# A change to a kernel

A Trainium2 kernel in raw Bass. Each change is traced through the code before it is run; then its result is given, and at the end why.

## The inputs

From the reference program:

~~~python
D_MODEL = 1024
BATCH = 1
SEQ = 256
DEPTH = 2
NORM_EPS = 1e-6
GLA_HEADS = 4
GLA_DV = D_MODEL // 8
GLA_DK = GLA_DV // 2
GLA_LOWRANK = 16
GLA_TAU = 16.0
GLA_CHUNK = 64
NSA_HEADS = 8
NSA_KV_GROUPS = 2
NSA_HEAD_DIM = D_MODEL // 16
CMP_BLOCK = 32
CMP_STRIDE = 16
CMP_HIDDEN = 4 * NSA_HEAD_DIM
SEL_BLOCK = 64
N_SELECT = 8
WINDOW = 512
Q_BLOCK = 128
D_INNER = 2 * D_MODEL
SSM_HEAD_DIM = 64
SSM_HEADS = D_INNER // SSM_HEAD_DIM
SSM_GROUPS = 4
SSM_STATE = 128
CONV_K = 4
SSM_CHUNK = 64
CONV_CH = D_INNER + 2 * SSM_GROUPS * SSM_STATE
FFN_DENSE = ((8 * D_MODEL // 3 + 127) // 128) * 128
N_EXPERTS = 8
TOP_K = 2
FFN_EXPERT = 7 * D_MODEL // 2
N_EVEN = (DEPTH + 1) // 2
N_ODD = DEPTH // 2
HYB_SPLITS = (GLA_HEADS * GLA_DK, GLA_HEADS * GLA_DK, GLA_HEADS * GLA_DV, GLA_LOWRANK, GLA_HEADS * GLA_DV,
              NSA_HEADS * NSA_HEAD_DIM, 6 * NSA_KV_GROUPS * NSA_HEAD_DIM, 3 * NSA_HEADS)
HYB_IN = sum(HYB_SPLITS)
SSM_SPLITS = (D_INNER, CONV_CH, SSM_HEADS)
def setup_inputs(seed=0):
    out = dict(first_inputs(seed))
    for name, value in second_inputs(seed + 1).items():
        if name != "x":
            out[name + "_2"] = value
    return out
def setup_inputs(seed=0):
    import zlib
    import numpy as np
    out = dict(_drawn_inputs(seed))
    spreads = {}
    factors = {'gla_gk_bias': 5.784,
     'gla_out_norm': 2.71,
     'nsa_cmp_pe': 5.432,
     'dense_mod_b': 3.024,
     'ssm_conv_b': 5.208,
     'ssm_d': 3.36,
     'moe_mod_b': 2.785,
     'norm1_g_2': 3.643,
     'ev_conv_b_2': 8.0,
     'ev_ln_g_2': 7.684,
     'ev_ln_b_2': 8.0,
     'ev_lq1_2': 6.696,
     'ev_lk1_2': 8.0,
     'ev_lq2_2': 8.0,
     'ev_lk2_2': 8.0,
     'ev_subln_g_2': 6.443,
     'od_hy_short_b_2': 8.0,
     'od_hy_b1_2': 8.0,
     'od_hy_freq1_2': 8.0,
     'od_hy_b2_2': 8.0,
     'od_hy_freq2_2': 8.0,
     'od_dn_alog_f_2': 8.0,
     'od_dn_dtb_f_2': 6.907,
     'od_dn_dtb_b_2': 3.666,
     'od_dn_norm_g_2': 8.0}
    for name, (base, spread) in spreads.items():
        noise = np.random.default_rng([zlib.crc32(name.encode()), seed]).standard_normal(out[name].shape)
        drawn = base * np.exp(spread * noise) if base else spread * noise
        out[name] = jnp.asarray(drawn.astype(out[name].dtype))
    for name, factor in factors.items():
        out[name] = (out[name] * factor).astype(out[name].dtype)
    return out
~~~

## The kernel

This version passes the check below. Parts that the changes do not touch are left out, as marked.

~~~python
from contextlib import ExitStack
import concourse.bass as bass
from concourse import mybir
import numpy as np
F32 = mybir.dt.float32
F32R = mybir.dt.float32r
U32 = mybir.dt.uint32
I32 = mybir.dt.int32
ALU = mybir.AluOpType
ACT = mybir.ActivationFunctionType
AX = mybir.AxisListType
MUL, ADD, SUB, MAX, MIN = ALU.mult, ALU.add, ALU.subtract, ALU.max, ALU.min
# ... lines 13 to 57 left out
        self.ap, self.name, self.before = ap, name, before
class Counts:
# ... lines 60 to 70 left out
    def take(self, *name, keep=False):
        while self.turn % 8 in self.kept.values():
            self.turn += 1
        i = self.turn % 8
        self.turn += 1
        b = Bank(self.banks[i], name, self.held_by[i])
        self.held_by[i] = name
        self.bank_of[name] = self.banks[i]
        if keep:
            self.kept[name] = i
        return b
    def forget(self):
        self.held_by = [h if i in self.kept.values() else None for i, h in enumerate(self.held_by)]
    def drop(self, *name):
        self.kept.pop(name)
# ... lines 86 to 89 left out
    def bank(self, *name):
        return self.bank_of[name]
class Signals:
# ... lines 93 to 99 left out
    def wait_ge(self, *name):
        if not self.c.counting:
            self._wait(*self.c.value[name])
        return self
    def wait_emptied(self, bank):
        if not self.c.counting and bank.before is not None:
            for one in self.c.emptied.get(bank.before, ()):
                self._wait(*one)
        return self
# ... lines 109 to 112 left out
    def done(self, *name, empties=None, frees=()):
        sem = name[0].split(".")[0] + "_" + WHO[self.who]
        self.n[sem] = self.n.get(sem, 0) + 1
        self.mine = (sem, self.n[sem])
        if self.c.counting:
            assert len(name) == 1 or name not in self.c.value, name
            assert self.c.signaller.setdefault(name[0], self.who) == self.who, name
            self.c.value[name] = self.mine
            if empties is not None:
                self.c.emptied.setdefault(empties, []).append(self.mine)
            for i in frees:
                self.c.freed.setdefault(i, []).append(self.mine)
        return self.c.sem(sem), 1
    def wait_freed(self, slot):
        if not self.c.counting:
            for one in self.c.freed[slot]:
                self._wait(*one)
# ... lines 130 to 179 left out
        self.sums = [(v, 14 * v + i, t) for v, k in enumerate(groups) for i in range(14) for t in range(k)]
# ... lines 181 to 310 left out
    def take(self, allowed, tag, key):
        place = min(allowed, key=lambda x: (self.key[x], x))
        before = self.holds.get(place)
        self.key[place], self.holds[place] = key, tag
        self.count[place] = self.count.get(place, 0) + 1
        return place, self.count[place], before
def program(nc, W, CS, SM, XIN, OUT):
    with ExitStack() as ctx:
# ... lines 319 to 337 left out
        counts = Counts(nc, ctx, banks)
# ... lines 339 to 376 left out
        def sm(name, a=0, b=None, p=(0, 128)):
            o, k = so[name]
            return sml[p[0]:p[1], o + a:o + (k if b is None else b)]
# ... lines 380 to 382 left out
        ident, ones, eps, one = cs("ident"), cs("ones"), cs("eps"), cs("ones", 0, 1)
        def mm(g, out, pairs, first=True, final=True, loose=False):
            n = len(pairs)
            for i, (l, r) in enumerate(pairs):
                kw = {"start": first and i == 0, "stop": final and i == n - 1}
                if loose:
                    kw["skip_group_check"] = True
                ins = g.matmul(out, l, r, **kw)
            return ins
# ... lines 392 to 413 left out
        def mod_pe(g, s):
            bank = {}
            def step(name, slots, j):
# ... lines 417 to 426 left out
                def sums():
# ... lines 428 to 434 left out
                def products(into):
# ... lines 436 to 439 left out
                    thin(g, into.ap[:, 256:512], rows, lambda k: by8(i)[:, k, :]).then_inc(*s.done("mod.thin", n + 1, frees=(i,)))
# ... lines 441 to 498 left out
        def sums_pe(g, s, x, tiles, wait):
            b = counts.take(x + ".sums")
            s.wait_emptied(b)
            for k, row in enumerate(tiles):
                wait(k)
                for i, (t, q) in enumerate(row):
                    ins = mm(g, b.ap[:, t:t + 1], [(q, one)], first=k == 0 and i == 0, final=k == len(tiles) - 1 and i == len(row) - 1, loose=True)
            ins.then_inc(*s.done(x + ".sums"))
        def table_act(g, s):
            g.activation(RT[:, 0:1], eps, ACT.Sqrt).then_inc(*s.done("table"))
        def root_act(g, s, x, at, n, rows):
            s.wait_ge(x + ".sums")
            g.activation(RT[:, at:at + n], counts.bank(x + ".sums")[:, 0:n], ACT.Sqrt, bias=eps, scale=1.0 / rows).then_inc(
                *s.done(x + ".root", empties=(x + ".sums",)))
        def rstd_dve(g, s, x, at, n):
            s.wait_ge(x + ".root")
            g.reciprocal(RT[:, at:at + n], RT[:, at:at + n]).then_inc(*s.done(x + ".rstd"))
# ... lines 516 to 567 left out
        def norm_dve(g, s, x, dst, weight, pair=None, M=None, shift_at=0, halves=(0,), between=None, first=None):
            for h in halves:
# ... lines 570 to 573 left out
                g.reciprocal(RN[:, c], RN[:, c]).then_inc(*s.done("norm.rstd", x, h))
# ... lines 575 to 604 left out
        def down_slot(g, s, x, name, i, n, acc, rhs, ready, load=True, free=True):
# ... lines 606 to 619 left out
            ins.then_inc(*s.done("down", x, i, frees=(sl,) if free else ()))
# ... lines 621 to 636 left out
        class Splits:
# ... lines 638 to 662 left out
            def make_dve(self, g, s, n):
                while self.made < n:
                    i = self.made
                    src, wait, sl = self.get(*self.names[i])
                    hi, lo = self.pair(i)
                    wait(s)
                    if i >= self.parts:
                        s.wait_ge(self.x + ".used", i - self.parts)
                    s.wait_ge(self.x + ".hi", i)
                    g.tensor_tensor(lo, src, hi.bitcast(F32), SUB).then_inc(*s.done(self.x + ".lo", i, frees=sl))
                    self.made += 1
        class InPlace(Splits):
# ... lines 675 to 679 left out
            def make_act(self, g, s, n):
                while self.made < n:
# ... lines 682 to 684 left out
                    for one in self.hi(i)[1]:
                        s.wait_ge(*one)
                    g.activation(self.pair(i)[0], src, ACT.Copy).then_inc(*s.done(self.x + ".hi", i))
                    self.made += 1
            def make_dve(self, g, s, n):
                while self.made < n:
                    i = self.made
                    src, wait, _ = self.get(*self.names[i])
                    high, low = self.pair(i)
                    wait(s)
                    s.wait_ge(self.x + ".hi", i)
                    g.tensor_tensor(low, src, high.bitcast(F32), SUB).then_inc(*s.done(self.x + ".lo", i))
                    self.made += 1
# ... lines 698 to 716 left out
        def softplus(g, s, act_done, x, u, z, q):
            s.wait_ge(*act_done)
            g.tensor_scalar(z, u, 2.0, None, ADD).then_inc(*s.done("plus"))
            s.own().reciprocal(z, z).then_inc(*s.done("plus"))
# ... lines 721 to 780 left out
        def hybrid_pe(g, s, bg):
# ... lines 782 to 787 left out
            def rows(u):
# ... lines 789 to 791 left out
                ins.then_inc(*s.done("hy.in", u, frees=(i,)))
            def tokens(u):
# ... lines 794 to 796 left out
                ins.then_inc(*s.done("hy.in", u, frees=(i,)))
            def keys_values(u):
# ... lines 799 to 802 left out
                ins.then_inc(*s.done("hy.in", u, frees=(i,)))
# ... lines 804 to 814 left out
            def compressed(j):
# ... lines 816 to 824 left out
                ins.then_inc(*s.done("hy.cmp_ps", j, frees=two))
# ... lines 826 to 867 left out
            thin(g, b.ap[:, 256:512], by8(i)[:, :, 32:64], lambda k: HT[:, k, 0:256]).then_inc(*s.done("hy.in", HY_LOW, frees=(i,)))
# ... lines 869 to 964 left out
            sums_pe(g, s, "hy.rms", [[(t, hy.sq[:, t * 128:t * 128 + 128]) for t in range(8)]], lambda k: s.wait_ge("hy.sq"))
# ... lines 966 to 983 left out
        def hybrid_act(g, s):
# ... lines 985 to 1016 left out
            s.own().activation(hy.t1, hy.t1, ACT.Ln, bias=one).then_inc(*s.done("hy.t1", 2))
# ... lines 1018 to 1073 left out
        def hybrid_dve(g, s, bg):
# ... lines 1075 to 1102 left out
            for k in range(2):
                s.wait_ge("hy.gk")
                g.tensor_scalar(hy.la[:, k, :], counts.bank("hy.gk")[:, k * 256:k * 256 + 256], sm("gk_bias", k, k + 1), None, ADD).then_inc(
# ... lines 1106 to 1175 left out
            def normalize(qt):
# ... lines 1177 to 1182 left out
                s.own().reciprocal(hy.su[qt], hy.su[qt]).then_inc(*s.done("hy.nm"))
# ... lines 1184 to 1195 left out
            for i in range(2):
                o2 = hy.oA[:, 2 * i:2 * i + 2, :].rearrange("p h t -> p (h t)")
                s.wait_ge("hy.rms.wide", i)
                g.scalar_tensor_tensor(out=o2, in0=o2, scalar=sm("gla_norm"), in1=counts.bank("hy.rms.wide", i)[:, :], op0=MUL, op1=MUL).then_inc(
# ... lines 1200 to 1355 left out
        def mamba_pe(g, s, bg):
            def project(n):
# ... lines 1358 to 1363 left out
                ins.then_inc(*s.done("ma.in", n, frees=(i,)))
                bg.go(ssm_steps(n))
            w = InPlace("ma", ma.names, split_hi, split_used, from_ring)
            def project3(n):
# ... lines 1368 to 1371 left out
                ins.then_inc(*s.done("ma.in", n, frees=(slot("ssm_in", n),)))
                bg.go(ssm_steps(n))
            def down_split(i, acc):
# ... lines 1375 to 1383 left out
                ins.then_inc(*s.done("ma.used", i + 6, frees=(slot("ssm_out", i),)))
# ... lines 1385 to 1414 left out
            def sums(q):
# ... lines 1416 to 1419 left out
                for k in range(4):
                    s.wait_ge("ma.sq", 4 * q + k)
                    for t in range(2):
                        c = 2 * (q % 3) + t
                        ins = mm(g, sums_bank[0].ap[:, c:c + 1], [(ma.sq[:, 4 * (q % 2) + k, t * 128:t * 128 + 128], one)],
                                 first=q in (0, 3) and k == 0 and t == 0, final=k == 3 and t == 1, loose=True)
                ins.then_inc(*(s.done("ma.sums", q) if q < 2 else s.done("ma.rmsA.sums" if q == 2 else "ma.rms3.sums")))
# ... lines 1427 to 1443 left out
            thin(g, b.ap[:, 0:256], by8(i), lambda k: HT[:, k, 0:256], lambda k: s.wait_ge("norm.h", "ssm", k, 0)).then_inc(*s.done("ma.dtS_ps", frees=(i,)))
# ... lines 1445 to 1498 left out
        def mamba_act(g, s):
# ... lines 1500 to 1513 left out
            for n in range(1, 13):
# ... lines 1515 to 1520 left out
                for m in (k, k + 1):
                    g.activation(ma.cv[:, m, :], ps[:, (m - k) * 256:(m - k) * 256 + 256], ACT.Identity, scale=sm("conv_w", 72 + m, 73 + m),
                                 bias=sm("conv_b", m, m + 1)).then_inc(*s.done("ma.tap", m, empties=("ma.in", n)))
                if n == 2:
# ... lines 1525 to 1527 left out
                    g.activation(ma.ea, sm("a_log"), ACT.Exp).then_inc(*s.done("ma.ea"))
# ... lines 1529 to 1546 left out
            def square(k):
                q = k // 4
                s.wait_ge("ma.yz", k)
                if q >= 2:
                    s.wait_ge("ma.sums", q - 2)
# ... lines 1552 to 1574 left out
        def mamba_dve(g, s, bg):
# ... lines 1576 to 1580 left out
            for n in range(1, 21):
# ... lines 1582 to 1603 left out
                if n <= 12:
                    k = conv_tiles(n)[0]
                    s.wait_ge("ma.pr", n).wait_ge("ma.pad")
                    for j in range(3):
                        for m in (k, k + 1):
                            s.wait_ge(*(("ma.cv", m, j - 1) if j else ("ma.tap", m)))
                            g.scalar_tensor_tensor(out=ma.cv[:, m, :], in0=ma.raw[:, raw_tile(n) + m - k, j:j + 256], scalar=sm("conv_w", 24 * j + m, 24 * j + m + 1),
# ... lines 1611 to 1614 left out
                if 11 <= n <= 12:
                    w.make_dve(g, s, n - 10)
# ... lines 1617 to 1627 left out
            def gated(q):
                s.wait_ge("ma.wide", q)
                R = counts.bank("ma.wide", q)[:, 0:256]
                for k in range(4 * q, 4 * q + 4):
                    g.scalar_tensor_tensor(out=ma.y[:, k, :], in0=ma.y[:, k, :], scalar=sm("gate_norm", k, k + 1), in1=R, op0=MUL,
                                           op1=MUL).then_inc(*s.done("ma.g", k, empties=("ma.wide", q) if k % 4 == 3 else None))
            def output(k):
                s.wait_ge("ma.y_ps", k)
                g.scalar_tensor_tensor(out=ma.cv[:, k, :], in0=ma.cv[:, k, :], scalar=sm("ssm_d", k, k + 1), in1=counts.bank("ma.y", k)[:, 0:256],
# ... lines 1637 to 1649 left out
            w.make_dve(g, s, 10)
# ... lines 1651 to 1658 left out
            for n in range(11, 15):
                bg.go()
                w.make_dve(g, s, n)
# ... lines 1662 to 1689 left out
        mo.router = sm("router").rearrange("p (k e) -> p k e", k=8)
# ... lines 1691 to 1753 left out
        def rank_dve(g, s):
# ... lines 1755 to 1759 left out
            g.scalar_tensor_tensor(out=size, in0=n, scalar=8.0, in1=cs("first"), op0=MUL, op1=ADD).then_inc(*s.done("mo.order"))
# ... lines 1761 to 1778 left out
        def route_dve(g, s, bg):
# ... lines 1780 to 1806 left out
            s.own().reciprocal(d[:, 2, :], d[:, 2, :]).then_inc(*s.done("mo.top"))
# ... lines 1808 to 1817 left out
        def experts_pe(g, s, p, load_flag=None):
# ... lines 1819 to 1833 left out
            def up(b):
                sums = line.sums[4 * b:4 * b + 4]
                bank = counts.take(p + ".gu", b)
                s.wait_emptied(bank)
                for e, _, _ in sums:
                    s.wait_ge(p + ".g", e, 1)
                for j, h in enumerate(line.halves(b)):
# ... lines 1841 to 1849 left out
                    for k in range(4):
                        for i, (e, n, t) in enumerate(sums):
                            ins = g.matmul(bank.ap[group(i), :], mo.hg[e % 2][:, 4 * h + k, group(t)], w[n][:, k, :], start=j == 0 and k == 0,
                                           stop=j == 1 and k == 3, skip_group_check=True)
                    ins.then_inc(*s.done(p + ".up", b, j, frees=used_up))
# ... lines 1855 to 1860 left out
            def down(n):
                e, i = n // 14, n % 14
                three_groups = line.groups[e] == 3
                if i == 0:
                    acc[e] = [counts.take(p + ".acc", e, x, keep=True) for x in range(line.groups[e] - 1)]
# ... lines 1866 to 1870 left out
                s.wait_ge(p + ".hd", line.last_up[n] // 2 * 2)
# ... lines 1872 to 1879 left out
                ins.then_inc(*s.done(p + ".down", n, frees=(tag,)))
                if i == 13:
                    for x in range(len(acc[e])):
                        counts.drop(p + ".acc", e, x)
# ... lines 1884 to 1949 left out
        def experts_dve(g, s, p, key, gate, load_flag=None):
# ... lines 1951 to 1960 left out
            def turn(b):
                s.wait_ge(p + ".turn", b)
                if b >= 4:
                    s.wait_ge(p + ".down", line.sums[4 * (b - 3) + 3][1])
                g.tensor_copy(mo.hid2[b % 4 // 2], counts.bank(p + ".turn", b)[:, :]).then_inc(*s.done(p + ".hd", b, empties=(p + ".turn", b)))
# ... lines 1966 to 2019 left out
        def moe_pe(g, s, bg):
# ... lines 2021 to 2023 left out
            first = counts.state()
            again.passes(lambda p, key: experts_pe(g, s, p))
            counts.back_to(first)
# ... lines 2027 to 2055 left out
        ev.U = m_.get(4 * 2 * 286)
        ev.Uv = ev.U.rearrange("p (m s t) -> p m s t", m=4, s=2)
# ... lines 2058 to 2070 left out
        ev.sq = ev.U[:, 0:2048]
# ... lines 2072 to 2078 left out
        def even_pe(g, s, bg):
            def rows(n, a, b_):
                for h in range(2):
                    ins = proj(g, slot("ev_in", n), h * 128, 128, counts.bank("ev.in", n, h)[:, a:b_], a, b_)
                    if a == 0:
                        ins.then_inc(*s.done("ev.in", n, h, frees=(slot("ev_in", n),) if h else ()))
# ... lines 2085 to 2088 left out
            def tokens(n):
                i = slot("ev_in", EV_V[n])
                wait_slot(s, i)
                for x in range(4):
# ... lines 2093 to 2096 left out
                    if x % 2:
                        ins.then_inc(*s.done("ev.v", n, x // 2, frees=(i,) if x == 3 else ()))
# ... lines 2099 to 2114 left out
            def values(i):
                x, h = ev.idx[i]
                k0 = 0 if x < 2 else 2
                if h == 0:
                    held[0] = counts.take("ev.o", x, keep=True)
# ... lines 2120 to 2123 left out
                if h == 3:
                    counts.drop("ev.o", x)
            def tiles_sums(p):
                sums_pe(g, s, f"ev.rms{p}", [[(4 * x + h, ev.sq[:, (8 * p + 4 * x + h) * 128:(8 * p + 4 * x + h) * 128 + 128]) for h in range(4)] for x in range(2)],
# ... lines 2128 to 2185 left out
        def even_act(g, s):
# ... lines 2187 to 2215 left out
            def smooth(m):
                s.wait_ge("ev.ln")
                g.activation(ev.C[:, m, :], ev.C[:, m, :], ACT.Silu, bias=sm("ln_b", m, m + 1), scale=sm("ln_g", m, m + 1)).then_inc(*s.done("ev.C", m))
# ... lines 2219 to 2262 left out
        def even_dve(g, s, bg):
# ... lines 2264 to 2266 left out
            l4 = sm("lqk").rearrange("p (a b d) -> p a b d", a=2, b=2)
# ... lines 2268 to 2275 left out
            def convolve(n):
                for j, m in taps[0:2 * n]:
                    c2 = ev.C[:, m, :].rearrange("p (s t) -> p s t", s=2)
                    u = ev.Uv[:, m, :, j:j + 256]
                    if j == 0:
                        g.tensor_scalar(c2, u, sm("ev_conv_w", m, m + 1), sm("ev_conv_b", m, m + 1), MUL, ADD).then_inc(*s.done("ev.tap", m, 0))
                    else:
                        s.wait_ge("ev.tap", m, j - 1)
                        g.scalar_tensor_tensor(out=c2, in0=u, scalar=sm("ev_conv_w", 4 * j + m, 4 * j + m + 1), in1=c2, op0=MUL, op1=ADD).then_inc(
# ... lines 2285 to 2292 left out
            for i in rope_order:
# ... lines 2294 to 2296 left out
                s.own().tensor_tensor(sw, counts.bank("ev.rope", i)[:, 0:256], cs("sin"), MUL).then_inc(*s.done("ev.rope", i, 0, empties=("ev.rope", i)))
# ... lines 2298 to 2302 left out
            s.own().tensor_scalar(lam[:, 4:5], sm("subln"), 0.8, None, MUL).then_inc(*s.done("ev.lam", 2))
            for t in range(17):
# ... lines 2305 to 2310 left out
                if t >= 1:
# ... lines 2312 to 2315 left out
                    g.reciprocal(ev.su[:, c:c + 2], ev.su[:, c:c + 2]).then_inc(*s.done("ev.cmb", i, 0))
# ... lines 2317 to 2325 left out
                if t in (7, 8):
                    c = slice((t - 7) * 256, (t - 7) * 256 + 256)
                    s.wait_ge("ev.root", t - 7)
                    g.reciprocal(RN[:, c], RN[:, c]).then_inc(*s.done("ev.rstd", t - 7))
# ... lines 2330 to 2361 left out
        def mlp_pe(g, s, q, bg):
# ... lines 2363 to 2366 left out
            for c in range(T // 256):
                hs = [x[:, :, c * 256:c * 256 + 256] for x in mlp_pairs(q)]
                for r in range(17):
# ... lines 2370 to 2384 left out
                    if r == 1:
                        acc = [counts.take(f"{p}.down{c}", k, keep=True) for k in range(4)]
# ... lines 2387 to 2436 left out
        def mlp_dve(g, s, q, bg):
            m, p, T = ml[q], f"m{q}", 512 - 256 * q
            w = Splits(p, m.names, m.fr, PARTS, from_ring)
            if q:
                w.make_dve(g, s, 3)
# ... lines 2442 to 2444 left out
            norm_dve(g, s, p, HT, mod_weight(f"ada{q}", 1), mlp_pairs(q), MN[f"ada{q}"][0], 24, first=lambda: w.make_dve(g, s, 1))
            if q == 0:
                w.make_dve(g, s, 3)
# ... lines 2448 to 2474 left out
        od = Stage()
        m_ = memory(7, 25900)
        with ExitStack() as first:
            od_low = first.enter_context(nc.sbuf_tensor("od_low", [128, 25900], F32R))
        zH_at = m_.at
        od.zH = m_.get(1024, "p (m t) -> p m t", m=4)
        od.gs = m_.get(1024, "p (m t) -> p m t", m=4)
        od.qT = m_.get(1024, "p (m t) -> p m t", m=4)
        kv_at = m_.at
        kv_ = m_.get(4096)
        od.kv = kv_.rearrange("p (m s t) -> p m s t", m=8, s=2)
        od.kT = od.kv[:, 0:4, :, :].rearrange("p m s t -> p m (s t)")
        od.beta, od.g, od.t1 = [m_.get(32, "p (x h) -> p x h", x=4) for _ in range(3)]
        od.ea, od.rn = m_.get(8), m_.get(8)
        od.cs = m_.get(128, "p (d i c) -> p d i c", d=2, i=4)
        od.ngc, od.kds, od.bb = [m_.get(32, "p (d c) -> p d c", d=2) for _ in range(3)]
        od.ecol = m_.get(64, "p (d n c) -> p d n c", d=2, n=2)
        od.sp = [m_.get(32, "p (x h) -> p x h", x=4) for _ in range(2)]
        early_ = m_.get(4160)
        od.rkv = early_.rearrange("p (m s t) -> p m s t", m=8, s=2)
        od.rv = early_[:, 0:12 * 258].rearrange("p (m t) -> p m t", m=12)
        od.Y = early_[:, 0:2048].rearrange("p (j c) -> p j c", j=4)
        od.utm = early_[:, 2048:3072].rearrange("p (x c) -> p x c", x=2)
        od.cv = m_.get(3072, "p (m t) -> p m t", m=12)
        od.tmp = m_.get(1024, "p (j c) -> p j c", j=2)
        tmp_ = od.tmp.rearrange("p j c -> p (j c)")
        od.a, od.nn, od.hd = [tmp_[0:64, i * 256:i * 256 + 256] for i in range(3)]
# ... lines 2502 to 2504 left out
        od.fl = hf_.rearrange("p (o x c) -> p o x c", o=4, x=2)
        od.xs = [od_low[:, late_at + i:late_at + i + 4096].rearrange("p (k t) -> p k t", k=8) for i in (4096, 0)]
        od.F2 = [late_[:, i:i + 2048].rearrange("p (j c) -> p j c", j=4) for i in (4096, 0)]
        od.U = late_[:, 6144:8192].rearrange("p (j c) -> p j c", j=4)
        od.rq = kv_[:, 0:1040].rearrange("p (m t) -> p m t", m=4)
        od.qsq = XT[:, 1, 0:4, :].rearrange("p k t -> p (k t)")
# ... lines 2511 to 2514 left out
        od.his = [od_low[:, i:i + 1024].rearrange("p (k c) -> p k c", k=8) for i in (kv_at + 3072, extra_at + 512, kv_at + 2048, zH_at)]
        od.bgr = extra_[:, 0:512]
        od.Lf = [kv_[:, 2048:3072], extra_[:, 0:1024]]
        od.L = [compact(x) for x in od.Lf]
        od.at = [x.rearrange("p (x h c) -> p x h c", x=2, h=4) for x in (kv_[:, 3072:3584], RN[:, :])]
        od.egb = [x.rearrange("p (h t) -> p h t", h=4) for x in (kv_[:, 3584:4096], extra_[:, 1024:1536])]
        od.qd = [XT[:, 1, 4 * d:4 * d + 4, :] for d in range(2)]
        od.X, od.XI, od.Aw, od.Cw = [[late_[:, i + 1024 * d:i + 1024 * d + 1024] for d in range(2)] for i in (0, 2048, 4096, 6144)]
        od.X, od.XI, od.A1 = [[compact(x) for x in y] for y in (od.X, od.XI, od.Aw)]
        od.Cm = [[compact(x) for x in (od.Cw[d], kv_[:, 1024 * d:1024 * d + 1024])] for d in range(2)]
        od.XIw, od.XIb = [od.Cm[d][0] for d in range(2)], od.A1
        od.WT = [early_[:, 0:2048], od.cv.rearrange("p m t -> p (m t)")[:, 0:2048]]
        od.WT = [x.rearrange("p (u n x h c) -> p u n x h c", u=2, n=2, x=2, h=4) for x in od.WT]
        od.S = [[kv_[:, 1024 * d + 512 * i:1024 * d + 512 * i + 512].rearrange("p (h v) -> p h v", h=4) for i in range(2)] for d in range(2)]
        od.v = [[late_[:, 1024 * d + 512 * i:1024 * d + 512 * i + 512] for i in range(2)] for d in range(2)]
        od.vk = [od.qT.rearrange("p m t -> p (m t)")[:, 512 * d:512 * d + 512] for d in range(2)]
        od.o = [x.rearrange("p (h t) -> p h t", h=4) for x in (od.Lf[0], od.Lf[1])]
        od.of = od.Lf[0]
        od.osq = late_[:, 2048:3072]
        od.ktm = hf_[:, 0:2048].rearrange("p (x c) -> p x c", x=4)
        od.vtm = hf_[:, 2048:4096].rearrange("p (x c) -> p x c", x=4)
        od.units = [(d, u) for d in range(2) for u in range(2)]
        od.late = [(0, 1), (1, 1), (0, 0), (1, 0)]
        class Halves:
# ... lines 2539 to 2553 left out
            def make_dve(self, g, s, n):
                for u in range(self.made, n):
                    high, low = self.pair(u)
                    wait_slot(s, self.slots[u // 2])
                    s.wait_ge("od.w_hi", u)
                    g.tensor_tensor(low, self.whole(u), high.bitcast(F32), SUB).then_inc(*s.done("od.w_lo", u))
                self.made = n
# ... lines 2561 to 2568 left out
        def hyena_slots():
            a, b, c = slot("w3", 0), slot("dft", 1), slot("dft", 0)
            w3 = flat(a)[0:64, :].rearrange("p (o c) -> p o c", o=4)
            D = flat(b)[:, 0:1024].rearrange("p (x f) -> p x f", x=2)
            B = flat(b)[:, 1024:2048].rearrange("p (x f) -> p x f", x=2)
            inv = flat(c)[:, 0:1024].rearrange("p (j t) -> p j t", j=4)
            decay = flat(c)[:, 1024:2048].rearrange("p (x c) -> p x c", x=2)
            return (a, b, c), w3, D, B, inv, decay
# ... lines 2577 to 2580 left out
        def k_square(m, t):
            return XT[:, 1, 2 * m + t // 2, t % 2 * 128:128 + t % 2 * 128]
        def odd_pe(g, s, bg):
            (i3, iA, iB), w3, D, B, inv, _ = hyena_slots()
# ... lines 2585 to 2589 left out
            def both(name, i):
                b = counts.take(name, i)
                s.wait_emptied(b)
                if i < 3:
# ... lines 2594 to 2597 left out
                    ins.then_inc(*s.done(name, i, frees=(sl,)))
                    return
                s.wait_ge("od.xlo", 0)
                u = 2 * (i - 3)
                half(u, b.ap[:, 0:256], 256).then_inc(*s.done("od.used", u))
                half(u + 1, b.ap[:, 256:512], 256).then_inc(*s.done(name, i, frees=(slot("od_in", i + 1),)))
            def kv(n):
                s.wait_ge("od.xlo", 1)
                for h in range(2):
# ... lines 2607 to 2620 stand in the diff
            norm_done(s, "odd", (0,))
            both("od.in", 0)
            norm_pe(g, s, "odd", (1,))
# ... lines 2624 to 2629 stand in the diff
            s.wait_emptied(b)
# ... lines 2631 to 2639 stand in the diff
                    sums_pe(g, s, "od.lq", [[(t, od.qsq[:, t * 128:t * 128 + 128]) for t in range(8)]], lambda k: s.wait_ge("od.qsq"))
                if i == 8:
                    spread_pe(g, s, "od.lq", 5, 8)
            kv(0)
            kv(1)
            s.wait_ge("od.sin", 1)
            wait_slot(s, i3)
            for o in range(4):
                for x in range(2):
                    b = counts.take("od.fl", o, x)
                    s.wait_emptied(b)
                    mm(g, b.ap[:, :], [(od.hd[:, x * 128:x * 128 + 128], w3[:, o, :])]).then_inc(*s.done("od.fl_ps", o, x, frees=(i3,) if o + x == 4 else ()))
            kv(2)
            kv(3)
            b = counts.take("od.bg")
            s.wait_emptied(b).wait_ge("od.bgr")
# ... lines 2656 to 2668 stand in the diff
                    b = counts.take("od.utm", o, x)
                    s.wait_emptied(b)
                    for c in range(4):
                        ins = g.transpose(b.ap[:, c * 128:c * 128 + 128], u[:, c, x * 128:x * 128 + 128], ident)
                    ins.then_inc(*s.done("od.utm_ps", o, x))
            def forward(o):
                s.wait_ge("od.utm", o, 1)
                for j in range(4):
# ... lines 2677 to 2684 stand in the diff
                for c in range(4):
                    if c % 2 == 0:
                        b = counts.take("od.y", o, c // 2)
                        s.wait_emptied(b)
                    ins = mm(g, b.ap[:, (c % 2) * 256:(c % 2) * 256 + 256], [(od.Y[:, j, c * 128:c * 128 + 128], inv[:, j, :]) for j in range(4)])
                    if c % 2:
                        ins.then_inc(*s.done("od.y_ps", o, c // 2, frees=(iB,) if o and c == 3 else ()))
# ... lines 2692 to 2699 left out
            def gates(d):
# ... lines 2701 to 2715 left out
                for u, right in ((0, od.kT), (0, od.qT), (1, od.kT)):
                    name = ("od.kk", d, u) if right is od.kT else ("od.kq", d)
                    b = counts.take(*name)
                    s.wait_emptied(b)
                    for e in range(8):
                        for n in range(2):
# ... lines 2722 to 2732 stand in the diff
                gd = od.g[:, :, 4 * d:4 * d + 4]
                for i, l in enumerate((mI[d], cs("cones"), bc(cs("cones", 0, 1), (128, 128)), bc(cs("cones", 64, 65), (128, 128)))):
                    ins = mm(g, b.ap[:, 64 * d + 16 * i:64 * d + 16 * i + 16].rearrange("p (x h) -> p x h", x=4), [(l, gd)])
            ins.then_inc(*s.done("od.cs_ps"))
            spread_pe(g, s, "od.lk", 13, 16)
            tokens(0)
# ... lines 2739 to 2786 left out
            def outputs(i):
                for h in range(4):
                    for d in range(2):
# ... lines 2790 to 2793 left out
                        ins = mm(g, counts.bank("od.o", d, i)[:, h * 64:h * 64 + 64], [(od.v[d][i % 2][q, h * 128:h * 128 + 128], od.at[d][q, x, h, :])],
                                 first=False, loose=True)
# ... lines 2796 to 2799 left out
            for i in range(8):
# ... lines 2801 to 2804 left out
                for h in range(4):
                    for d, x, n in now:
                        q = slice(64 * n, 64 * n + 64)
                        ins = mm(g, b[d].ap[q, h * 128:h * 128 + 128], [(od.XIb[d][q, x, h, :], od.vtm[q, x, h * 128:h * 128 + 128])],
                                 first=h == 0, final=i == 0, loose=True)
                        if i == 0 and h == 3:
                            ins.then_inc(*s.done("od.ws_ps", d, i))
                for h in range(4 if i else 0):
                    for d, x, n in now:
# ... lines 2814 to 2816 left out
                        ins = mm(g, b[d].ap[q, h * 128:h * 128 + 128], [(od.WT[d][:, x // 2, n, x % 2, h, :], od.S[d][i % 2][:, h, :])],
                                 first=False, loose=True)
# ... lines 2819 to 2836 left out
                for d, x, n in now:
                    if x < 2:
# ... lines 2839 to 2841 left out
                        for h in range(4):
                            ins = mm(g, b.ap[:, h * 64:h * 64 + 64], [(od.S[d][i % 2][:, h, :], od.qd[d][:, h, c0:c0 + 64])], first=h == 0, final=False,
                                     loose=True)
                        ins.then_inc(*s.done("od.os_ps", d, i))
            outputs(7)
            sums_pe(g, s, "od.rms", [[(t, od.osq[:, t * 128:t * 128 + 128]) for t in range(8)]], lambda k: s.wait_ge("od.osq"))
# ... lines 2848 to 2850 left out
        def odd_act(g, s):
# ... lines 2852 to 2861 left out
            def sine(i):
                s.wait_ge("od.arg", i)
                g.activation(od.hd, od.a, ACT.Sin).then_inc(*s.done("od.sin", i))
# ... lines 2865 to 2875 left out
            def square_k(n):
                s.wait_ge("od.ks", n)
                g.activation(XT[:, 1, 4 * n:4 * n + 4, :], od.kT[:, 2 * n:2 * n + 2, :].rearrange("p m (s t) -> p (m s) t", s=2), ACT.Square).then_inc(
                    *s.done("od.ksq", n))
            def absolute(o):
                s.wait_ge(*(("od.rn_ps", 0) if o else ("od.kv", 7)))
                s.wait_ge("od.fl", 2 * o + 1, 1)
                g.activation(od.U, od.fl[:, 2 * o:2 * o + 2, :, :].rearrange("p o x c -> p (o x) c"), ACT.Abs).then_inc(*s.done("od.abs", o))
            def filters(o):
                for j in range(4):
                    s.wait_ge("od.F_ps", o, j)
                    g.activation(od.F2[o][:, j, :], counts.bank("od.F", o, j)[:, :], ACT.Copy).then_inc(*s.done("od.F", o, j, empties=("od.F", o, j)))
            def tokens(o):
                for x in range(2):
                    s.wait_ge("od.utm_ps", o, x)
                    g.activation(od.utm[:, x, :], counts.bank("od.utm", o, x)[:, :], ACT.Copy).then_inc(*s.done("od.utm", o, x, empties=("od.utm", o, x)))
            def forward(o):
                for j in range(4):
                    s.wait_ge("od.U_ps", o, j)
                    if o:
                        s.wait_ge("od.Y", 0)
                    else:
                        s.wait_ge("od.rn_ps", 1)
                    g.activation(od.U[:, j, :], counts.bank("od.U", o, j)[:, :], ACT.Copy).then_inc(*s.done("od.U", o, j, empties=("od.U", o, j)))
# ... lines 2900 to 2963 left out
            g.activation(od.ea, sm("dn_alog"), ACT.Exp).then_inc(*s.done("od.ea"))
# ... lines 2965 to 2968 left out
            root_act(g, s, "od.lk", 13, 16, 1)
# ... lines 2970 to 3023 left out
        def odd_dve(g, s, bg):
# ... lines 3025 to 3036 left out
            def conv_q(i):
                s.wait_ge("od.raw", i)
                conv("od.cq", 2 * i, lambda m: od.qT[:, m, :], lambda m, j: od.rq[:, m, j:j + 256], lambda m, j: sm("dn_w", 12 * j + m, 12 * j + m + 1), None, 5)
            def conv_hy(n):
                s.wait_ge("od.raw", 4 + n)
                conv("od.cv", 2 * n, lambda m: od.cv[:, m, :], lambda m, j: od.rv[:, m, j:j + 256], lambda m, j: sm("hy_w", 12 * j + m, 12 * j + m + 1),
                     lambda m: sm("hy_b", m, m + 1), 3)
            def conv_kv(n):
                s.wait_ge("od.rkv", 2 * n + 1)
                conv("od.ck", 2 * n, lambda m: od.kv[:, m, :, :], lambda m, j: od.rkv[:, m, :, j:j + 256],
                     lambda m, j: sm("dn_w", 12 * j + 4 + m, 12 * j + 5 + m), None, 5)
            def argument(i):
                b, f = (("hy_b1", "hy_f1"), ("hy_b2", "hy_f2"))[i]
                s.wait_ge(f"od.f{i + 1}_ps")
                if i:
                    s.wait_ge("od.sin", 0)
                s.own().tensor_scalar(od.a, counts.bank(f"od.f{i + 1}")[0:64, 0:256], sm(b, p=(0, 64)), sm(f, p=(0, 64)), ADD, MUL).then_inc(
# ... lines 3054 to 3059 left out
            def product(o):
                F, Y, U, tmp = od.F2[o], od.Y, od.U, od.tmp
                Ur, Ui, Fr, Fi = U[:, 0:2, :], U[:, 2:4, :], F[:, 0:2, :], F[:, 2:4, :]
                s.wait_ge("od.U", o, 3).wait_ge("od.F", o, 3)
# ... lines 3064 to 3071 left out
                s.own().tensor_tensor(Y[0:1, 0, :], U[0:1, 0, :], F[0:1, 0, :], MUL).then_inc(*s.done("od.prod"))
                s.own().tensor_tensor(Y[0:1, 2, :], U[0:1, 2, :], F[0:1, 2, :], MUL).then_inc(*s.done("od.Y", o))
            def scaled(o):
                for i in range(4):
# ... lines 3076 to 3078 left out
                    g.tensor_scalar(tmp_[:, 256 * i:256 * i + 256], counts.bank("od.y", o, i // 2)[:, (i % 2) * 256:(i % 2) * 256 + 256],
                                    od.rn[:, 4 * o + i:4 * o + i + 1], None, MUL).then_inc(*s.done("od.z0", o, i, empties=("od.y", o, i // 2) if i % 2 else None))
            def gated(o):
                u = od.cv[:, 0:4, :] if o == 0 else od.zH
                xg = od.cv[:, 4 + 4 * o:8 + 4 * o, :]
                for i in range(4):
                    y = tmp_[:, 256 * i:256 * i + 256]
                    s.wait_ge("od.z0", o, i)
                    g.scalar_tensor_tensor(out=y, in0=u[:, i, :], scalar=sm("hy_skip", 4 * o + i, 4 * o + i + 1), in1=y, op0=MUL, op1=ADD).then_inc(
# ... lines 3088 to 3129 left out
            norm_dve(g, s, "odd", HT, mod_weight("ada1", 0), halves=(1,))
            w = Halves()
            def x_lo(h):
                c = slice(h * 256, h * 256 + 256)
                s.wait_ge("od.xhi", h)
                g.tensor_tensor(od.xs[1][:, :, c], HT[:, :, c], od.xs[0][:, :, c].bitcast(F32), SUB).then_inc(*s.done("od.xlo", h))
# ... lines 3136 to 3143 stand in the diff
            w.make_dve(g, s, 8)
            conv_hy(0)
            w.make_dve(g, s, 10)
            conv_hy(1)
            w.make_dve(g, s, 12)
            conv_hy(2)
            rstd_dve(g, s, "od.lq", 5, 8)
            w.make_dve(g, s, 14)
            conv_hy(3)
            w.make_dve(g, s, 16)
# ... lines 3154 to 3160 left out
            w.make_dve(g, s, 18)
# ... lines 3162 to 3166 left out
            w.make_dve(g, s, 20)
            conv_kv(0)
            wait_slot(s, slots[2])
            for o in range(4):
                for x in range(2):
                    s.wait_ge("od.fl_ps", o, x)
                    g.tensor_tensor(od.fl[:, o, x, :], counts.bank("od.fl", o, x)[:, :], decay[:, x, :], MUL).then_inc(
                        *s.done("od.fl", o, x, empties=("od.fl", o, x), frees=(slots[2],) if o + x == 4 else ()))
                if o == 1:
                    w.make_dve(g, s, 22)
# ... lines 3177 to 3179 left out
            g.tensor_tensor(od.g, counts.bank("od.bg")[:, 0:64].rearrange("p (x h) -> p x h", x=4)[:, :, 8:16], bc(sm("dn_dtb").unsqueeze(1), (128, 4, 8)),
# ... lines 3181 to 3184 left out
            rstd_dve(g, s, "od.lk", 13, 16)
            conv_kv(3)
            s.wait_ge("od.cs_ps")
            g.tensor_copy(od.cs.rearrange("p d i c -> p (d i c)"), counts.bank("od.cs")[:, 0:128]).then_inc(*s.done("od.cs", empties=("od.cs",)))
            s.own()
            for d in range(2):
                g.tensor_tensor(od.kds[:, d, :], od.cs[:, d, 1, :], od.cs[:, d, 0, :], SUB).then_inc(*s.done("od.kd0", d))
            g.tensor_scalar(od.ngc, od.cs[:, :, 0, :], -1.0, None, MUL).then_inc(*s.done("od.ngc"))
            for d in range(2):
                s.wait_ge("od.egc", d)
                bb = od.bb[:, d, :].rearrange("p (x h) -> p x h", x=4)
                g.tensor_tensor(bb, bb, od.beta[:, :, 4 * d:4 * d + 4], MUL).then_inc(*s.done("od.bb", d))
            s.wait_ge("od.rn_ps", 1)
            g.reciprocal(od.rn, counts.bank("od.rn")[:, 0:8]).then_inc(*s.done("od.rn", empties=("od.rn",)))
            for i in range(4):
                v = kf[:, i * 512:i * 512 + 512]
                s.wait_ge("od.lk.wide", i)
                g.tensor_tensor(v, v, counts.bank("od.lk.wide", i)[:, :], MUL).then_inc(*s.done("od.kn", i, empties=("od.lk.wide", i)))
            product(0)
            scaled(0)
            gated(0)
            gates(0)
            product(1)
            gates(1)
            idb = bc(cs("idc").unsqueeze(1), (128, 8, 64))
            for d, u in od.units:
                s.wait_ge("od.cm", d, 0)
# ... lines 3212 to 3241 left out
            for i in range(8):
# ... lines 3243 to 3252 left out
                for d, x, n in now if i < 7 else ():
# ... lines 3254 to 3257 left out
                    else:
                        s.wait_ge("od.sd", d, i)
# ... lines 3260 to 3265 left out
            for i in range(2):
                s.wait_ge("od.rms.wide", i)
                v = od.of[:, i * 512:i * 512 + 512]
                g.scalar_tensor_tensor(out=v, in0=v, scalar=sm("dn_norm"), in1=counts.bank("od.rms.wide", i)[:, :], op0=MUL, op1=MUL).then_inc(
                    *s.done("od.on", i, empties=("od.rms.wide", i)))
            s.own().tensor_tensor(od.of, od.of, od.gs.rearrange("p m t -> p (m t)"), MUL).then_inc(*s.done("od.og"))
        def odd_pool(g, s):
# ... lines 3273 to 3289 left out
            for i in range(1, 7):
                for d in range(2):
# ... lines 3292 to 3295 left out
                    g.tensor_tensor(od.S[d][(i + 1) % 2], od.S[d][i % 2], bc(od.ecol[:, d, n, 4 * x:4 * x + 4].unsqueeze(2), (128, 4, 128)), MUL).then_inc(
                        *s.done("od.sd", d, i))
# ... lines 3298 to 3341 left out
        def vector(g, s):
# ... lines 3343 to 3348 left out
            final_dve(g, s, "fin0", sm("final_norm"))
# ... lines 3350 to 3353 left out
            final_dve(g, s, "fin1", sm("final_g"))
            s.barrier("end")
        def scalar(g, s):
# ... lines 3357 to 3360 left out
            g.activation(SC[:, :], sm("c"), ACT.Silu).then_inc(*s.done("silu", "condition"))
            s.wait_ge("sc.zero")
            g.activation(hy.SC1[:, :, 0], sm("c"), ACT.Silu).then_inc(*s.done("silu", "first"))
# ... lines 3364 to 3368 left out
            g.activation(SC2[:, :, 0:2], sm("c2").rearrange("p (c k) -> p k c", c=2), ACT.Silu).then_inc(*s.done("silu"))
# ... lines 3370 to 3389 left out
        counts.counting = False
# ... lines 3391 to 3408 left out
def constants():
# ... lines 3410 to 3422 left out
    c["sin"] = np.sin(ang) * np.where((p % 32) < 16, -1.0, 1.0)[:, None]
# ... lines 3424 to 3445 left out
    zz[0:33] = np.concatenate([tl[:, None], np.cos(a), -np.sin(a)], 1).T
# ... lines 3447 to 3461 left out
    c["first"] = np.broadcast_to(np.where(np.arange(8) == 0, 4096.0, -np.arange(8)), (128, 8))
# ... lines 3463 to 3465 left out
def dft():
# ... lines 3467 to 3471 left out
    sn = np.sin(th)
    D = np.concatenate([np.cos(th), -sn], 1)
    D[:, 256] = alt
    B = np.concatenate([np.cos(th), sn], 1)
    B[:, 256] = alt
    B[0, :] = 0.0
    I = np.concatenate([2 * np.cos(th), -2 * sn], 1) / 512
    I[:, 0] = 1.0 / 512
    I[:, 256] = alt / 512
    I = I.T
# ... lines 3482 to 3484 left out
    delta = np.abs(np.linspace(lo, hi, 512, dtype=f))
    tl = np.linspace(0.0, 1.0, 256, dtype=f)[:, None]
    dec = np.exp(-(tl * delta).astype(f64))
    return np.stack([np.concatenate([tile(D), tile(B)], 1), np.concatenate([tile(I), tile(dec)], 1)]).astype(f)
def small(x):
# ... lines 3490 to 3501 left out
    d = {
# ... lines 3503 to 3521 left out
        "hy_w2": rows(g["od_hy_w2_2"][0]), "hy_b2": rows(g["od_hy_b2_2"].T), "hy_f2": rows(g["od_hy_freq2_2"].T),
# ... lines 3523 to 3530 left out
def weights(x):
# ... lines 3532 to 3545 left out
    od, si = g["od_w_in_2"][0], g["ssm_w_in"][0]
    w3 = np.zeros((1, 128, SLOT), np.float32)
    w3[0, 0:64] = g["od_hy_w3_2"][0]
    F, X = 2816, 3584
# ... lines 3550 to 3587 left out
~~~

## The check

Each version is built for the chip and then run in the instruction-level simulator with its race detector on. The run must end, and the outputs must be finite and agree with the reference within bounds. A version can fail by a data race, a semaphore race, a deadlock, NaN or inf, wrong values, a read of memory that it has not written, or a refusal by the build. The simulator fills memory that was never written with NaN and refuses most reads of bytes that still belong to an earlier tile.

## Change 1, to the kernel above

~~~diff
--- before.py
+++ after.py
@@ -2607,14 +2607,23 @@
                     b = counts.take("od.kv", 2 * n + h)
                     s.wait_emptied(b)
                     half(14 + 2 * n + h, b.ap[:, :], 512).then_inc(*s.done("od.kv", 2 * n + h, frees=(slot("od_in", 11 + n),) if h else ()))
-            def rn(o):
-                if o == 0:
-                    b = counts.take("od.rn")
-                    s.wait_emptied(b)
-                s.wait_ge("od.abs", o)
-                for c in range(4):
-                    ins = mm(g, counts.bank("od.rn")[:, 4 * o + c:4 * o + c + 1], [(od.U[:, j, c * 128:c * 128 + 128], one) for j in range(4)])
-                ins.then_inc(*s.done("od.rn_ps", o))
+            def rn(o, i):
+                if i == 0:
+                    if o == 0:
+                        b = counts.take("od.rn")
+                        s.wait_emptied(b)
+                    s.wait_ge("od.abs", o)
+                c, j = i // 4, i % 4
+                ins = mm(g, counts.bank("od.rn")[:, 4 * o + c:4 * o + c + 1], [(od.U[:, j, c * 128:c * 128 + 128], one)], first=j == 0, final=j == 3, loose=True)
+                if i == 15:
+                    ins.then_inc(*s.done("od.rn_ps", o))
+            def key_sums(i):
+                if i == 0:
+                    b = counts.take("od.lk.sums")
+                    s.wait_emptied(b).wait_ge("od.ksq", 1)
+                ins = mm(g, counts.bank("od.lk.sums")[:, i:i + 1], [(k_square(i // 4, i % 4), one)], first=i == 0, final=i == 15, loose=True)
+                if i == 15:
+                    ins.then_inc(*s.done("od.lk.sums"))
             b = counts.take("od.f1")
             s.wait_emptied(b)
             mm(g, b.ap[0:64, 0:256], [(sm("hy_w1", p=(0, 33)), cs("zT", p=(0, 33)))]).then_inc(*s.done("od.f1_ps"))
@@ -2624,6 +2633,9 @@
             both("od.in", 1)
             down_end("m0.down1")
             both("od.in", 2)
+            b = counts.take("od.f2")
+            s.wait_emptied(b).wait_ge("od.sin", 0)
+            mm(g, b.ap[0:64, 0:256], [(sm("hy_w2", p=(0, 64)), od.hd)]).then_inc(*s.done("od.f2_ps"))
             norm_done(s, "odd", (1,))
             i = slot("od_in", 3)
             b = counts.take("od.bgr")
@@ -2631,9 +2643,6 @@
             wait_slot(s, i)
             ins = thin(g, b.ap, by8(i), lambda k: HT[:, k, :])
             ins.then_inc(*s.done("od.bgr_ps", frees=(i,)))
-            b = counts.take("od.f2")
-            s.wait_emptied(b).wait_ge("od.sin", 0)
-            mm(g, b.ap[0:64, 0:256], [(sm("hy_w2", p=(0, 64)), od.hd)]).then_inc(*s.done("od.f2_ps"))
             for i in range(3, 10):
                 both("od.in", i)
                 if i == 6:
@@ -2656,13 +2665,18 @@
             for x in range(4):
                 ins = mm(g, b.ap[:, 16 * x:16 * x + 16], [(od.bgr[:, x * 128:x * 128 + 128], cs("sel", 0, 16))])
             ins.then_inc(*s.done("od.bg"))
-            sums_pe(g, s, "od.lk", [[(4 * m + t, k_square(m, t)) for m in range(4) for t in range(4)]], lambda k: s.wait_ge("od.ksq", 1))
             def filters(o):
                 for j in range(4):
                     b = counts.take("od.F", o, j)
                     s.wait_emptied(b)
                     js = slice(j * 128, j * 128 + 128)
-                    mm(g, b.ap[:, :], [((D, B)[sd][:, x, js], od.fl[:, 2 * o + sd, x, :]) for sd in range(2) for x in range(2)]).then_inc(*s.done("od.F_ps", o, j))
+                    for i in range(4):
+                        sd, x = i // 2, i % 2
+                        ins = mm(g, b.ap[:, :], [((D, B)[sd][:, x, js], od.fl[:, 2 * o + sd, x, :])], first=i == 0, final=i == 3, loose=True)
+                        for n in range(8 * j + 2 * i, 8 * j + 2 * i + 2) if o == 0 and j < 2 else ():
+                            key_sums(n)
+                            rn(0, n)
+                    ins.then_inc(*s.done("od.F_ps", o, j))
             def tokens(o):
                 u = od.cv[:, 0:4, :] if o == 0 else od.zH
                 for x in range(2):
@@ -2677,8 +2691,11 @@
                     b = counts.take("od.U", o, j)
                     s.wait_emptied(b)
                     js = slice(j * 128, j * 128 + 128)
-                    mm(g, b.ap[:, :], [(D[:, x, js], od.utm[:, x, :]) for x in range(2)]).then_inc(
-                        *s.done("od.U_ps", o, j, frees=(iA,) if o and j == 3 else ()))
+                    for x in range(2):
+                        ins = mm(g, b.ap[:, :], [(D[:, x, js], od.utm[:, x, :])], first=x == 0, final=x == 1, loose=True)
+                        for n in range(8 * j + 4 * x, 8 * j + 4 * x + 4) if o == 0 and j < 2 else ():
+                            rn(1, n)
+                    ins.then_inc(*s.done("od.U_ps", o, j, frees=(iA,) if o and j == 3 else ()))
             def back(o):
                 s.wait_ge("od.Y", o)
                 wait_slot(s, iB)
@@ -2722,11 +2739,9 @@
                             t = slice((2 * u + e // 4) * 128 + 64 * n, (2 * u + e // 4) * 128 + 64 * n + 64)
                             ins = mm(g, b.ap[64 * n:64 * n + 64, 64 * e:64 * e + 64], [(od.kT[:, e % 4, t], right[:, e % 4, t])])
                     ins.then_inc(*s.done(name[0] + "_ps", *name[1:]))
-            rn(0)
             wait_slot(s, iA)
             s.wait_ge("od.fl", 3, 1)
             filters(0)
-            rn(1)
             b = counts.take("od.cs")
             s.wait_emptied(b).wait_ge("od.g")
             for d in range(2):
@@ -3136,8 +3151,8 @@
             argument(0)
             conv_q(0)
             x_lo(0)
+            w.make_dve(g, s, 2)
             argument(1)
-            w.make_dve(g, s, 2)
             conv_q(1)
             w.make_dve(g, s, 4)
             x_lo(1)
~~~

### Trace

1. The hunks in order.
   - `rn(o)` becomes `rn(o, i)`, for each o one of 16 single matmuls into four of `od.rn` columns 0-7.
   - `key_sums(i)` is new. It writes 16 columns of `od.lk.sums`.
   - The `od.f2` take, wait and matmul move ahead of `norm_done(s, "odd", (1,))` and of `od.bgr`.
   - `sums_pe(... "od.lk" ...)` is removed. `filters(0)` now interleaves `key_sums` and `rn(0, n)` for j = 0 and 1.
   - `forward(0)` interleaves `rn(1, n)` for j = 0 and 1.
   - The calls `rn(0)` and `rn(1)` around `filters(0)` are gone.
   - On the Vector queue, `w.make_dve(g, s, 2)` moves ahead of `argument(1)`.

2. Index coverage of `rn(0, n)`. In `filters(0)`, n runs over `range(8*j + 2*i, 8*j + 2*i + 2)`. For j=0 this gives i=0: 0,1 through i=3: 6,7. For j=1 it gives 8,9 through 14,15. All 16 values appear once, with c = n//4 and j = n%4. Inside `rn` the name j is local, so the outer j is untouched. `od.rn_ps` 0 is signalled at n=15.

3. Index coverage of `rn(1, n)`. In `forward(0)`, `range(8*j + 4*x, 8*j + 4*x + 4)` gives 0-3, 4-7, 8-11, 12-15. Coverage is complete, and `od.rn_ps` 1 is signalled in j=1, x=1.

4. Do the interleaved groups damage one another? F, the key sums and rn lie in different banks because each has its own `take`. Within `od.rn`, each column's start clears bits for the bank, but earlier columns are already complete, and the Trainium skill's PSUM page says only bits are cleared, not data. Column c's four matmuls run without another start in that bank. For the key sums only i=0 starts. Later columns find clear bits and overwrite, as in `sums_pe`. The values hold.

5. Waits that left with the removed blocks. `sums_pe` waited on `od.ksq` 1, and `key_sums(0)` keeps that wait. `rn(0)` waited on `od.abs` 0, and `rn(0, 0)` keeps it. `od.abs` 1 is waited on at `rn(1, 0)`. `absolute(1)` needs `od.rn_ps` 0, now signalled inside `filters(0)`, and `od.fl` 3 1, already required before `filters(0)`. No wait is lost.

6. Is `od.U` overwritten before `rn(1)` reads it? ACT's `forward(0)` waits `od.rn_ps` 1 before each copy into `od.U`. PE writes `od.U_ps` 0 0 and 0 1 to PSUM and issues rn(1) without needing that copy first, unless a bank needs emptying. So bank rotation decides.

7. The rotation. `take` uses `self.turn % 8` and adds one; none of the printed takes here asks for `keep`. Call the bank of `od.rn` r. Order in the new code: F(0,0) at r-2, `od.lk.sums` at r-1 (`key_sums(0)` runs before `rn(0, 0)`), `od.rn` at r. Then come:
   - F(0,1) at r+1, F(0,2) at r+2, F(0,3) at r+3
   - `od.cs` at r+4
   - `spread_pe(g, s, "od.lk", 13, 16)`

8. How many banks does `spread_pe` take? Its body is left out, but the Vector code reads `counts.bank("od.lk.wide", i)[:, :]` for i in 0..3, each a full 512-column bank and each recorded as emptied separately. At least four takes follow: r+5, r+6, r+7, r+8. The fourth is bank r again, so its `before` is `("od.rn",)`. An extra take or another bank kept would only bring r round sooner.

9. What does emptying `od.rn` require? The only printed emptier is Vector's `s.wait_ge("od.rn_ps", 1)` followed by `g.reciprocal(od.rn, counts.bank("od.rn")[:, 0:8])` with `empties=("od.rn",)`. In the old code `rn(1)` ran right after `filters(0)`, before `od.cs` and the spread, so that signal could arrive. In the new code `od.rn_ps` 1 comes only from `forward(0)`.

10. Can `forward(0)` precede the spread? It starts with `s.wait_ge("od.utm", o, 1)`. That needs ACT's copy of `od.utm_ps` 0 1, which PE produces in `tokens(0)`, and the printed context places `tokens(0)` after `spread_pe`. So on the PE queue the order is spread, `tokens(0)`, `forward(0)`.

11. Following it: at the take for `od.lk.wide` 3, PE waits for the reciprocal. Vector's reciprocal waits for `od.rn_ps` 1. PE would issue that increment only later, after the wait it is stopped at. This is a cycle of two engines, independent of timing.

12. Might the unseen spread omit the emptied wait? Then the later banks close the same cycle. Vector's `od.kn` multiplies, the only emptiers of the four wide banks, stand after the reciprocal. Past the spread, `tokens(0)` takes r+9 and r+10, then `od.U` 0 0 takes r+11 and 0 1 takes r+12; those held F and cs, emptied without rn. So only the bank-r wait decides. Without it, the spread would write over live rn sums in columns 0-3, since the wide result fills the bank. Every printed `take` in `odd_pe` is paired with `s.wait_emptied(b)`, and the old code needed this very wait to protect the reciprocal of `od.rn` from `od.lk.wide` 3. The wait must therefore stand for the passing version to be race-free.

13. The f2 move. `od.sin` 0 depends on `argument(0)`, which Vector still issues before anything that needs f2. `make_dve(…, 2)` waits for `od.w_hi` 0 and 1. Those come from ACT, whose order around `sine(0)` is left out. The printed waits show no dependence of these halves on f2. The operands are unchanged: `od.hd` and `hy_w2` on 64 partitions, out at `[0:64, 0:256]`.

14. Weighing. The sums and indices come out right, and the operands stay legal. The finding is the long life of `od.rn`: its second half is now produced after eight further takes of an eight-bank rotation, so its bank comes round while PE itself still owes the signal that would free it. The forecast is that the kernel stops with PE waiting at `od.lk.wide` 3 and Vector waiting for `od.rn_ps` 1, on every schedule.

Verdict before the run: it deadlocks (chance of passing: 4 in 100).

### Result

The version failed with a data race.

~~~text
PsumBankConflict: PSUM bank conflict (core 0): Activation READ(ps6) and the earlier PE WRITE(ps6) both use PSUM bank 6, partitions 0-31, and nothing orders them: the earlier instruction is PE instruction #11957 and engine Activation is only synchronized with PE instructions through #11956.
Prior Instruction I-27252 :  PE Matmult out=[dt.float32@ps6_set+14:[[512, 128], [1, 1]]] in=[dt.float32@cst_set+128:[[3977, 128], [1, 1]], dt.float32@XT_set+3840:[[4096, 128], [1, 128]]] start_tensor_calc=False stop_tensor_calc=False tile_size=(128, 128) tile_position=(0, 0) 
Current Instruction I-38550 : ACT Activation wait:S[s_od_pe]>=42 out=[dt.float32@RT_set+13:[[40, 128], [1, 16]]] in=[dt.float32@ps6_set:[[512, 128], [1, 16]], dt.float32@cst_set+256:[[3977, 128], [1, 1]], 1, 0] func=ActivationFunctionType.Sqrt  update:S[s_od_act]++1
~~~

## Trying a fix

PE #11957 writes `ps6` column 14: `key_sums(14)`. Activation waits for `s_od_pe` 42, orders only through #11956, and reads 16 columns. `done` numbers signals in call order. In `filters(0)`, j = 1, `key_sums(15)` and `rn(0, 15)` take their numbers before `od.F_ps` 0 1, but that increment is attached afterwards to the earlier F matmul `ins`. So F raises the semaphore to the number meant for the sums. The change's late `ins.then_inc` sets this off; `od.U_ps` 0 1 against `od.rn_ps` 1 repeats it. F can be signalled at its last matmul, before the sums that follow it. Steps 7 to 11 also hold: `od.rn_ps` 1 must precede the spread, so `rn(1, n)` in `forward(0)` is itself at fault. After `filters(0)` cures both, without altering the rotation.

~~~diff
--- before.py
+++ after.py
@@ -2674,8 +2674,9 @@
                         sd, x = i // 2, i % 2
                         ins = mm(g, b.ap[:, :], [((D, B)[sd][:, x, js], od.fl[:, 2 * o + sd, x, :])], first=i == 0, final=i == 3, loose=True)
+                        if i == 3:
+                            ins.then_inc(*s.done("od.F_ps", o, j))
                         for n in range(8 * j + 2 * i, 8 * j + 2 * i + 2) if o == 0 and j < 2 else ():
                             key_sums(n)
                             rn(0, n)
-                    ins.then_inc(*s.done("od.F_ps", o, j))
             def tokens(o):
                 u = od.cv[:, 0:4, :] if o == 0 else od.zH
@@ -2694,6 +2695,4 @@
                     for x in range(2):
                         ins = mm(g, b.ap[:, :], [(D[:, x, js], od.utm[:, x, :])], first=x == 0, final=x == 1, loose=True)
-                        for n in range(8 * j + 4 * x, 8 * j + 4 * x + 4) if o == 0 and j < 2 else ():
-                            rn(1, n)
                     ins.then_inc(*s.done("od.U_ps", o, j, frees=(iA,) if o and j == 3 else ()))
             def back(o):
@@ -2743,4 +2742,6 @@
             s.wait_ge("od.fl", 3, 1)
             filters(0)
+            for n in range(16):
+                rn(1, n)
             b = counts.take("od.cs")
             s.wait_emptied(b).wait_ge("od.g")
~~~

Every `od` increment on PE now stands in the order of its number, so the wait for `od.lk.sums` covers all 16 columns. `od.rn_ps` 1 is issued before `od.lk.wide` 3 asks for its bank, as in the passing order. The six takes before `od.cs` keep their total. The remaining risk is a left-out Activation order that needs a sum sooner than the interleaved F work gives it, which seems small. Chance of passing: 88 in 100.

The patched version passed the check.

The run confirms that the patched version passes the check; it was not run on a chip. The patch cures the fault, and no hunk was tested alone. It gives up the interleaving of `rn(1, n)` with `forward(0)`; that of `key_sums` and `rn(0, n)` stays. The cause's "must precede the spread" holds only while `od.rn` stays in rotation: `take` also offers `keep`. That part, and the forecast's "Every `od` increment", rest partly on left-out lines.

## Why change 1 failed

The rule comes from the code: `self.n[sem] = self.n.get(sem, 0) + 1` gives a signal its value when `done` is called, so on a shared semaphore the calls of `done` must follow the order of the instructions that carry them. Before the change each `mm` group of F and U was signalled at once, with no other signal in between.

A run on a chip could go wrong. The Trainium skill's PSUM page gives an error and wrong data for a write and a read colliding in one bank and quadrant, and columns 14 and 15 may be unfinished.

The trace in hindsight. Step 2 fell short. It checked that n covers 0 to 15 and closed with "`od.rn_ps` 0 is signalled at n=15", assuming that a named signal is met by its own increment. No step set the trailing `ins.then_inc(*s.done("od.F_ps", o, j))` beside the printed counter in `done`. Step 3 missed the same for `od.U_ps`. Step 6 then took the wait on `od.rn_ps` 1 as protection for `od.U` and concluded that bank rotation decides; in the failing version, if `forward(0)` were reached, that wait would be met at the second matmul of `od.U_ps` 0 1, before `rn(1, 12)` to `rn(1, 15)` have read `od.U`. Step 5 found the wait names kept but not their values, and step 14's "The sums and indices come out right" fails with them.

The cycle of steps 7 to 11 is likely real, but no run reached it, and the body of `spread_pe` is not printed. The patched version avoids it by issuing `rn(1, n)` before the spread. Step 12 names the wrong take for the old code: there `od.lk.sums` and `od.rn` came before all four F banks, so, with four takes in the spread, `od.lk.wide` 2 met the bank of `od.rn`, not 3. Its sentence "Then the later banks close the same cycle" is also false by its own count: with four takes in the spread, the four wide banks come round only from `od.U` 0 2 on, after PE has issued `rn(1, 15)`. Step 14 ranked the cycle first without looking for an earlier race.

To carry over. When instructions that carry their own signals are interleaved into a group whose signal is attached after the loop, list the calls of `done` beside the instructions that carry them; on a shared counting semaphore, where the two orders differ, a wait for a signal can be met before the instruction that carries it has completed.
